# A change to a kernel

A Trainium2 kernel in raw Bass. Each change is traced through the code before it is run; then its result is given, and at the end why.

## The inputs

From the reference program:

~~~python
D_MODEL = 1024
BATCH = 1
SEQ = 256
DEPTH = 2
SC_GROUPS = 8
SC_WIDTH = 512
SC_WIDTH_CONV = 3
CF_GROUPS = 8
CF_WIDTH = 512
CF_WIDTH_CONV = 31
EV_IN = 3 * SC_WIDTH + 2 * CF_WIDTH
EV_OUT_IN = SC_WIDTH + CF_WIDTH
LRU_HEADS = 8
LRU_WIDTH = 512
LRU_BLOCK = LRU_WIDTH // LRU_HEADS
LRU_CONV = 4
LRU_C = 8.0
DIL_PATTERNS = ((128, 1), (512, 4), (2048, 16))
N_DIL_GROUPS = len(DIL_PATTERNS)
DIL_HEADS = 4
DIL_HEAD_DIM = 64
DIL_OUT = DIL_HEADS * DIL_HEAD_DIM
DIL_QKV = N_DIL_GROUPS * DIL_OUT
ATTN_BLOCK = 128
OD_IN = 2 * LRU_WIDTH + 3 * DIL_QKV
OD_OUT_IN = LRU_WIDTH + DIL_OUT
D_FF = 2816
FFN_CONV = 3
N_EVEN = (DEPTH + 1) // 2
N_ODD = DEPTH // 2
EPS = 1e-6
MIX_WIDTH = D_MODEL
POOL_WIDTH = MIX_WIDTH // 2
POOL_WINDOWS = (2, 4, 8, 16)
POOL_GROUPS = len(POOL_WINDOWS)
POOL_GC = POOL_WIDTH // POOL_GROUPS
N_HEADS = 4
QK_NOPE = 128
QK_ROPE = 64
V_HEAD = 128
QK_HEAD = QK_NOPE + QK_ROPE
MLA_WIDTH = N_HEADS * V_HEAD
Q_LORA = 384
KV_LORA = 256
Q_BLOCK = 128
def setup_inputs(seed=0):
    out = dict(first_inputs(seed))
    for name, value in second_inputs(seed + 1).items():
        if name != "x":
            out[name + "_2"] = value
    return out
def setup_inputs(seed=0):
    import zlib
    import numpy as np
    out = dict(_drawn_inputs(seed))
    spreads = {}
    factors = {'ev_cf_conv_b': 4.728,
     'ev_cf_ln_b': 8.0,
     'od_lru_conv_b': 3.863,
     'od_lru_ba': 32.679,
     'od_lru_bx': 8.0,
     'od_q_norm_g': 8.0,
     'od_k_norm_g': 8.0,
     'ffn_conv_b': 8.0,
     'ada_b_2': 6.86,
     'ffn1_norm_2': 8.0,
     'mix_norm_2': 6.043,
     'pool_scale_2': 6.293,
     'q_a_norm_2': 8.0,
     'kv_a_norm_2': 8.0,
     'ffn2_norm_2': 8.0}
    for name, (base, spread) in spreads.items():
        noise = np.random.default_rng([zlib.crc32(name.encode()), seed]).standard_normal(out[name].shape)
        drawn = base * np.exp(spread * noise) if base else spread * noise
        out[name] = __import__('jax').numpy.asarray(drawn.astype(out[name].dtype))
    for name, factor in factors.items():
        out[name] = (out[name] * factor).astype(out[name].dtype)
    return out
~~~

## The kernel

This version passes the check below. Parts that the changes do not touch are left out, as marked.

~~~python
from contextlib import ExitStack
import concourse.bass as bass
from concourse import mybir
F32 = mybir.dt.float32
F32R = mybir.dt.float32r
BF16 = mybir.dt.bfloat16
I32 = mybir.dt.int32
ALU = mybir.AluOpType
ACT = mybir.ActivationFunctionType
AX = mybir.AxisListType
P = 128
D = 1024
S = 256
KD = D // P
F = 2816
FB = 256
NFB = F // FB
EPS = 1e-6
NB = S // P
RAW = 3
SPL = 3
UNIT = 2048
ADA_RING = 4
N_ADA = 18
SC = CF = 512
TAPS = 31
LRU = 512
QKV = 768
QH, HN, HR, HV = 4, 128, 64, 128
# ... lines 30 to 75 left out
PCOL, NPG, PG_ROWS = place_params()
CONST = {}
def const_layout():
    at = 0
    for name, n in (("ident", P), ("mask", 3 * 2 * P), ("ones", P), ("headones", P), ("rot", P), ("cmask", 2 * P),
                    ("krdup", P), ("krrot", P), ("edge", 4 * 16), ("freq", 1), ("eps", 1), ("one", 1)):
        CONST[name] = (at, n)
        at += n
    return at
NCONST = const_layout()
def constants():
    import numpy as np
    c = np.zeros((P, NCONST), np.float32)
    def put(name, v):
        a, n = CONST[name]
        c[:v.shape[0], a:a + n] = v.reshape(v.shape[0], n)
# ... lines 92 to 94 left out
    steps = P + q - k
# ... lines 96 to 120 left out
    put("freq", np.tile(inv, 4)[:, None])
# ... lines 122 to 124 left out
class Steps:
    def __init__(self, eng, sem):
        self.eng, self.sem, self.n = eng, sem, 0
    def mark(self, ins):
        ins.then_inc(self.sem, 1)
        self.n += 1
        return self.n
    def wait(self, n):
        self.eng.wait_ge(self.sem, n)
    def link(self, ins):
        self.wait(self.mark(ins))
def stream():
    base, n = {}, 0
    for name, k in ([("ev_in", 10), ("ev_out", 4), ("ffn0", 33), ("od_in", 13), ("od_out", 4), ("ffn1", 33)]
                    + [(f"{s}{l}", k) for l in range(2) for s, k in
                       (("fa", 33), ("w_in", 5), ("q_b", 2), ("kv_b", 1), ("w_out", 4), ("fb", 33))]):
        base[name] = n
        n += k
    return base, n
U0, NUNITS = stream()
FFNS = ["ffn0", "ffn1", "fa0", "fb0", "fa1", "fb1"]
UNIT_SIZE = {}
# ... lines 147 to 151 left out
EV_ORDER = [6, 7, 8, 9, 0, 1, 2, 3, 4, 5]
OD_ORDER = list(range(13))
W_ORDER = [2, 3, 4, 0, 1]
FILL, _n = {}, 0
# ... lines 156 to 158 left out
    FILL[_name] = _n
    _n += _k
NORMS = ["mix0", "ffn0", "mix1", "ffn1", "fa0", "w0", "fb0", "fa1", "w1", "fb1", "final"]
ADA_SUMS = {"ffn0": 5, "ffn1": 4, "fa0": 5, "fb0": 4}
ADA_GAP = {"mix1": 5, "fa0": 4, "w0": 5, "fa1": 4}
ADA, ADA_AT, _a = {}, {}, 0
for (_ffn, _k), _name in zip(ADA_SUMS.items(), ADA_GAP):
    assert ADA_GAP[_name] == _k
    ADA_AT[_ffn] = ADA[_name] = _a
    _a += _k
assert _a == N_ADA
N_PAR = len(param_rows()) + 2
TWO_PI = 6.283185307179586
def two_pi_parts():
    import math
    parts, rest = [], TWO_PI
    for _ in range(3):
        e = math.floor(math.log2(rest)) - 7
        part = math.floor(rest / 2.0 ** e) * 2.0 ** e
        parts.append(part)
        rest -= part
    return parts + [rest]
def build(nc, A, const, out):
    ctx = ExitStack()
    with ctx:
        def sb(name, shape, dt=F32):
            return ctx.enter_context(nc.sbuf_tensor(name, shape, dt))
        def sem(name):
            return ctx.enter_context(nc.semaphore(name))
# ... lines 188 to 190 left out
        ada = sb("ada", [P, ADA_RING, D])
        X = sb("X", [P, KD, S])
        HH = sb("HH", [P, KD, S], F32R)
        HL = sb("HL", [P, KD, S], F32R)
        T = sb("T", [P, KD, S])
        Z = sb("Z", [P, 6672])
        AC = Z[:, 0:5 * D].rearrange("p (v d) -> p v d", d=D)
        WK = sb("WK", [P, 4608])
        FH = sb("FH", [P, 2, 2, S], F32R)
        FL = sb("FL", [P, 2, 2, S], F32R)
        PR = sb("PR", [P, NPG * P])
        MOD = sb("MOD", [P, N_ADA * KD])
        CN = sb("CN", [P, NCONST])
        GM = sb("GM", [P, 6, KD])
        HG = sb("HG", [P, 4, KD])
        CA = sb("CA", [P, KD])
        SM = sb("SM", [P, 48])
        COS = sb("COS", [P, S])
        SIN = sb("SIN", [P, S])
        RT = sb("RT", [P, 512])
        RS = sb("RS", [P, 512])
        ZB = sb("ZB", [P, P], BF16)
        PW = sb("PW", [P, 4, P])
        PX = WK[:, 4096:4608].rearrange("p (t c) -> p t c", c=P)
        PS = ctx.enter_context(nc.psum_tensor("PS", [P, 8, 512], F32))
        def bank(i, a=0, n=512, rows=slice(0, P)):
            return PS[rows, i, a:a + n]
        def banks(i, n):
            return PS[:, i:i + n, :].rearrange("p b c -> p (b c)")
        def cn(name, rows=P):
            a, n = CONST[name]
            return CN[0:rows, a:a + n]
        def pc(name, i=0, n=1):
            return PR[:, PCOL[name] + i:PCOL[name] + i + n]
        def cols(t, a, n, w=S):
            return t[:, a:a + n * w].rearrange("p (t s) -> p t s", s=w)
        def pairs(ap, w=S):
            return ap.rearrange("p (t s) -> p t s", s=w)
        def over(ap, n):
            return ap.unsqueeze(1).to_broadcast([ap.shape[0], n, ap.shape[1]])
        mask = cn("mask").rearrange("p (g k) -> p g k", g=3)
        x_in, const_in, par_in, pos_in = sem("x_in"), sem("const_in"), sem("par_in"), sem("pos_in")
        raw_in = [sem(f"raw_in{i}") for i in range(RAW)]
        hi_done = sem("hi_done")
        split_done = sem("split_done")
        w_used = sem("w_used")
        ada_in = [sem(f"ada_in{i}") for i in range(ADA_RING)]
        ada_sum = sem("ada_sum")
        ada_used = sem("ada_used")
        ada_out = sem("ada_out")
        aux_in = [sem(f"aux_in{i}") for i in range(3)]
        dv, av = sem("dv"), sem("av")
        x_ready = sem("x_ready")
        sq_ready = sem("sq_ready")
        stat, root = sem("stat"), sem("root")
        t_ready = sem("t_ready")
        hh_ready, h_ready = sem("hh_ready"), sem("h_ready")
        acc = sem("acc")
        g_first = sem("g_first")
        g_tap = sem("g_tap")
        g_act = sem("g_act")
        f_ready = sem("f_ready")
        fh_ready, fl_ready = sem("fh_ready"), sem("fl_ready")
        z_out = sem("z_out")
        o_done = sem("o_done")
        events = {}
        def ev(name):
            if name not in events:
                events[name] = sem("ev_" + name)
            return events[name]
        EV = {"U": 0, "V": 1144, "A": 2168, "B": 3192, "C": 4216, "P": 5240}
        OD = {"Q": 0, "K": 1536, "V": 3072, "X": 4608, "G": 5644}
        ML = {"C": 0, "KX": 1280, "QN": 1536, "QR": 2560, "KN": 3072, "KR": 4096, "V": 4352, "U": 5376}
# ... lines 264 to 306 left out
        def parts_of(n):
            c = UNIT_SIZE.get(n, UNIT)
            src = raw[:, n % RAW, 0:c]
            if n - U0["q_b0"] not in (0, 1) and n - U0["q_b1"] not in (0, 1):
                return [(lambda w: w[:, n % SPL, 0:c], src)]
            src = src.rearrange("p (k h c) -> p k h c", k=3, h=2)
            def place(a, m):
                return lambda w: w[:, n % SPL, 0:c].rearrange("p (k n) -> p k n", k=3)[:, :, a:a + 2 * m].rearrange(
                    "p k (h c) -> p k h c", h=2)
            return [(place(0, HN), src[:, :, :, 0:HN]), (place(2 * HN, HR), src[:, :, :, HN:HN + HR])]
        block = ctx.enter_context(nc.Block())
        @block.sync
        def _(sp):
            sp.dma_start(Z[:, 0:2048].rearrange("p (b d) -> p b d", b=NB),
                         A["x"][0].rearrange("(b p) d -> p b d", p=P)).then_inc(x_in, 16)
            def load(n, src, view, off=0):
                if n >= RAW:
                    sp.wait_ge(split_done, n - RAW + 1 + 6 * off)
                slot = raw[:, n % RAW, 0:UNIT_SIZE.get(n, UNIT)]
                sp.dma_start(view(slot), src).then_inc(raw_in[n % RAW], 16)
            def load_in(n0, w, order, width):
                w = w.rearrange("(k p) n -> p k n", p=P)
                k = w.shape[1]
                for i, pair in enumerate(order):
                    c = min(256, width - 256 * pair)
                    load(n0 + i, w[:, :, 256 * pair:256 * pair + c], lambda s: s.rearrange("p (k n) -> p k n", k=k))
            aw = A["ada_w_2"].rearrange("l (k p) n -> p l k n", p=P)
            def load_ada(step):
                g, k = divmod(step, KD)
                if step >= ADA_RING:
                    sp.wait_ge(ada_sum, step - ADA_RING + 1)
                l, v = divmod(g, N_ADA // 2)
                sp.dma_start(ada[:, step % ADA_RING], aw[:, l, k, v * D:(v + 1) * D]).then_inc(ada_in[step % ADA_RING], 16)
            def load_ffn(name, gate, up, down):
                n0 = U0[name]
                gate, up = (w.rearrange("(k p) n -> p k n", p=P) for w in (gate, up))
                down = down.rearrange("(j k p) n -> p j k n", k=2, p=P)
                def wide(n, w, j):
                    load(n, w[:, :, j * FB:(j + 1) * FB], lambda s: s.rearrange("p (k n) -> p k n", k=KD))
                def tall(n, j):
                    load(n, down[:, j:j + 1, :, :], lambda s: s.rearrange("p (j k n) -> p j k n", j=1, k=2))
                def ada_part(j, *ks):
                    if name in ADA_AT and 1 <= j <= 2 * ADA_SUMS[name]:
                        for k in ks:
                            load_ada(KD * ADA_AT[name] + 4 * (j - 1) + k)
# ... lines 352 to 365 left out
            load_in(U0["ev_out"], A["ev_w_out"][0], range(4), D)
            load_ffn("ffn0", A["ffn_w_gate"][0], A["ffn_w_up"][0], A["ffn_w_down"][0])
            load_in(U0["od_in"], A["od_w_in"][0], OD_ORDER, 3328)
            load_in(U0["od_out"], A["od_w_out"][0], range(4), D)
            load_ffn("ffn1", A["ffn_w_gate"][1], A["ffn_w_up"][1], A["ffn_w_down"][1])
            for l in range(2):
                load_ffn(f"fa{l}", A["ffn1_w_gate_2"][l], A["ffn1_w_up_2"][l], A["ffn1_w_down_2"][l])
# ... lines 373 to 378 left out
                     lambda s: s.rearrange("p (k n) -> p k n", k=2))
                load_in(U0[f"w_out{l}"], A["w_out_2"][l], range(4), D)
                load_ffn(f"fb{l}", A["ffn2_w_gate_2"][l], A["ffn2_w_up_2"][l], A["ffn2_w_down_2"][l])
            for b in range(NB):
                sp.wait_ge(ev("o_sb"), 2 * (b + 1))
                sp.dma_start(out[0].rearrange("(b p) d -> b p d", p=P)[b],
                             Z[:, b * D:(b + 1) * D]).then_inc(o_done, 16)
            sp.wait_ge(o_done, 16 * NB)
        @block.gpsimd
        def _(pool):
            pool.memset(ZB[:], 0.0).then_inc(ev("zeros"), 1)
            pool.memset(PW[:], 0.0).then_inc(ev("aux0"), 1)
            pool.memset(PX, 0.0).then_inc(ev("aux0"), 1)
            pool.wait_ge(ev("aux0"), 2)
            for h in range(8):
                for W, src in ((PW, A["od_lru_wa"]), (PX, A["od_lru_wx"])):
                    s = 64 * (h % 2)
                    pool.dma_start(W[s:s + 64, h // 2, s:s + 64], src[0, h]).then_inc(aux_in[0], 16)
            pool.wait_ge(ev("lru_gates"), 4)
            pool.dma_start(PW[:], A["pool_w_2"][0].rearrange("g c d -> c g d")).then_inc(aux_in[1], 16)
            pool.wait_ge(ev("pool_full"), 1)
            pool.dma_start(PW[:], A["pool_w_2"][1].rearrange("g c d -> c g d")).then_inc(aux_in[2], 16)
        @block.tensor
        def _(pe):
            mm = pe.matmul
            H, F = (HH, HL), (FH, FL)
            def product(dst, lhs, rhs, k_tiles, first=True, fill=None):
                order = [(k, a, b) for k in range(k_tiles) for a, b in ((0, 0), (0, 1), (1, 0))]
                if fill:
                    order = [(k, a, 0) for k in range(k_tiles) for a in (0, 1)] + [(k, 0, 1) for k in range(k_tiles)]
                for i, (k, a, b) in enumerate(order):
                    if fill and k % 2 == 0 and a == 0:
                        pe.wait_ge((hh_ready, h_ready)[b], FILL[fill] + k // 2 + 1)
                    last = mm(dst, lhsT=lhs(a, k), rhs=rhs(b, k), start=first and i == 0,
                              stop=first and i == len(order) - 1, skip_group_check=not first)
                return last
            def weights(n, k_tiles, off=0):
                pe.wait_ge(split_done, n + 1 + 6 * off)
                v = [w[:, n % SPL, 0:UNIT_SIZE.get(n, UNIT)].rearrange("p (k n) -> p k n", k=k_tiles)
                     for w in (wh, wl)]
                return lambda part, k, a, m: v[part][:, k, a:a + m]
            def ada_units(name):
                if ADA[name]:
                    pe.wait_ge(ada_out, ADA[name])
                pe.wait_ge(ada_sum, KD * (ADA[name] + ADA_GAP[name]))
                for a in range(ADA_GAP[name]):
                    for t in range(KD):
                        last = mm(bank(6, KD * a + t, 1), lhsT=AC[:, a, t * P:(t + 1) * P],
                                  rhs=cn("ones")[:, 0:1], start=True, stop=True)
                    last.then_inc(ada_used, 1)
            def norm(name):
                v = NORMS.index(name)
                for t in range(KD):
                    if t % 2 == 0:
                        pe.wait_ge(sq_ready, 4 * v + t // 2 + 1)
                    last = mm(bank(7, 0, S), lhsT=cn("ones"), rhs=cols(WK, 0, KD)[:, t, :],
                              start=t == 0, stop=t == KD - 1)
                last.then_inc(stat, 1)
                if name in ADA_GAP:
                    ada_units(name)
            def project(n, bk, k_tiles=KD, fill=None, token=False, narrow=P):
                w = weights(n, k_tiles)
                for m in range(2):
                    if token:
                        last = product(bank(bk, m * S, S), lambda p, k: H[p][:, k, m * P:(m + 1) * P],
                                       lambda p, k: w(p, k, 0, 256), k_tiles)
                    else:
                        c = narrow if m else P
                        last = product(bank(bk, m * S, S, slice(0, c)), lambda p, k: w(p, k, m * P, c),
                                       lambda p, k: H[p][:, k, :], k_tiles, fill=None if m else fill)
                last.then_inc(w_used, 1)
            def ffn(f, name):
                n0, fb = U0[FFNS[f]], f * NFB
                for i in range(4):
                    mm(pairs(bank(i), P), lhsT=ZB[:], rhs=over(ZB[:], 4), start=True, stop=False, skip_group_check=True)
                def wide(n, bk, off=0, fill=None):
                    w = weights(n, KD, off)
                    for m in range(2):
                        last = product(bank(bk, m * S, S), lambda p, k: w(p, k, m * P, P),
                                       lambda p, k: H[p][:, k, :], KD, fill=None if m else fill)
                    last.then_inc(w_used, 1)
                def down(n, par, j, off=0, ends=False):
                    w = weights(n, 2, off)
                    pe.wait_ge(fl_ready, j + (fb + 1))
                    for m in range(KD):
                        last = product(bank(m // 2, (m % 2) * S, S), lambda p, k: w(p, k, m * P, P),
                                       lambda p, k: F[p][:, par, k, :], 2, first=False)
                        if ends and m in (1, 3, 5):
                            last.then_inc(acc, 1)
                    last.then_inc(w_used, 1)
                wide(n0, 4, fill=name)
                if name in ADA_GAP:
                    pe.wait_ge(ada_out, ADA[name] + ADA_GAP[name])
                wide(n0 + 1, 6)
                with pe.Fori(0, 5) as i:
                    for b in range(2):
                        pe.wait_ge(f_ready, 2 * i + (fb + b + 1))
                        wide(n0 + 2 + 3 * b, 5 - b, i)
                        pe.wait_ge(f_ready, 2 * i + (fb + b + 2))
                        wide(n0 + 3 + 3 * b, 6, i)
                        down(n0 + 4 + 3 * b, b, 2 * i + b, i)
                down(n0 + 32, 0, NFB - 1, ends=True)
            def attend(st, l, rounds):
                R = len(rounds)
# ... lines 483 to 495 left out
                def turn(r):
                    rd = rounds[r]
                    pe.wait_ge(ev(st + "_probs"), l * R + r + 1)
                    if r and rd["pt"] == rounds[r - 1]["pt"]:
                        pe.wait_ge(ev(st + "_turned"), l * R + r)
                    flat = banks(rd["pt"], rd["ns"])
                    for c in range(rd["w"] * len(rd["heads"]) // P):
                        last = pe.transpose(flat[:, c * P:(c + 1) * P],
                                            WK[:, rd["S"] + c * P:rd["S"] + (c + 1) * P], cn("ident"))
                    last.then_inc(ev(st + "_pt"), 1)
                def values(r):
                    rd = rounds[r]
                    pe.wait_ge(ev(st + "_turned"), l * R + r + 1)
                    if r and rd["o"] == rounds[r - 1]["o"]:
                        pe.wait_ge(ev(st + "_taken"), l * R + r)
                    for dst, chain in rd["values"]:
                        for i, (v, c) in enumerate(chain):
                            last = mm(dst, lhsT=v, rhs=WK[:, rd["PT"] + c * P:rd["PT"] + (c + 1) * P],
                                      start=i == 0, stop=i == len(chain) - 1)
                    last.then_inc(ev(st + "_o"), 1)
# ... lines 516 to 547 left out
            def qk_stat(i):
                pe.wait_ge(z_out, 10 + 4 + i + 1)
                if i:
                    pe.wait_ge(ev("qk_root"), i)
                mm(bank(7), lhsT=cn("headones"), rhs=WK[:, (i % 2) * 512:(i % 2 + 1) * 512],
                   start=True, stop=True).then_inc(ev("qk_stat"), 1)
# ... lines 554 to 585 left out
            for l in range(2):
# ... lines 587 to 599 left out
                for i in range(2):
                    w = weights(U0[f"q_b{l}"] + i, 3)
                    if i == 0:
                        pe.wait_ge(h_ready, FILL[f"cqn{l}"] + 1)
                    hq = lambda p, k: H[p][:, k, :]
                    for a in range(2):
# ... lines 606 to 655 left out
        def _(act):
            A_ = act.activation
            act.dma_start(CN[:], const).then_inc(const_in, 16)
            for name, src, index, rows in param_rows():
# ... lines 660 to 670 left out
                act.dma_start(dst, v.rearrange("(t p) -> t p", p=P)).then_inc(par_in, 16)
            act.dma_start(RS[:, S:2 * S].bitcast(I32), A["positions_2"].to_broadcast([P, S])).then_inc(pos_in, 16)
            def hi(n, off=0):
                if n >= NUNITS:
                    return
                act.wait_ge(raw_in[n % RAW], 16 * (n // RAW + 1) + 16 * (6 // RAW) * off)
                if n >= SPL:
                    act.wait_ge(w_used, n - SPL + 1 + 6 * off)
                for dst, src in parts_of(n):
                    last = A_(dst(wh), src, ACT.Copy)
                last.then_inc(hi_done, 1)
            def norm(name, shift=None, deferred=None):
                v = NORMS.index(name)
                for i in range(4):
                    act.wait_ge(x_ready, 4 * v + i + 1)
                    A_(cols(WK, 0, KD)[:, 2 * i:2 * i + 2, :], X[:, 2 * i:2 * i + 2, :], ACT.Square).then_inc(sq_ready, 1)
                act.wait_ge(stat, v + 1)
                A_(RT[:, 0:S], bank(7, 0, S), ACT.Sqrt, scale=1.0 / D, bias=cn("eps")).then_inc(root, 1)
                if name == "final":
                    return
                for c in range(4):
                    act.wait_ge(t_ready, 4 * v + c + 1)
                    if shift is None:
                        A_(HH[:, 2 * c:2 * c + 2, :], T[:, 2 * c:2 * c + 2, :], ACT.Copy).then_inc(hh_ready, 1)
                    else:
                        for t in (2 * c, 2 * c + 1):
                            last = A_(HH[:, t, :], T[:, t, :], ACT.Identity, bias=MOD[:, shift + t:shift + t + 1])
                        last.then_inc(hh_ready, 1)
                if deferred is not None:
                    hi(deferred)
            def fill(chunks, ready):
                for c in range(chunks):
                    ready(c)
                    A_(HH[:, 2 * c:2 * c + 2, :], T[:, 2 * c:2 * c + 2, :], ACT.Copy).then_inc(hh_ready, 1)
            def out_units(n0):
                for u in range(3):
                    hi(n0 + u + 3)
            def ffn(f):
                n0, fb, conv = U0[FFNS[f]], f * NFB, f < 2
                def part(j, par, ng, nu, nd, off=0):
                    C = WK[:, par * 512:(par + 1) * 512]
                    gate = 4 + par
                    act.wait_ge(w_used, ng + 1 + 6 * off)
                    if not (isinstance(j, int) and j == 0):
                        act.wait_ge(f_ready, j + fb)
                    if conv:
                        for m in range(2):
                            c = PCOL[f"fcw{f}"] + 2 * 22 + m
                            b = PCOL[f"fcb{f}"] + m
                            last = A_(C[:, m * S:(m + 1) * S], bank(gate, m * S, S), ACT.Identity,
                                      scale=PR[:, bass.ds(2 * j + c, 1)], bias=PR[:, bass.ds(2 * j + b, 1)])
                        last.then_inc(g_first, 1)
                    else:
                        A_(C, bank(gate), ACT.Silu).then_inc(g_act, 1)
                    hi(ng + 3, off)
                    if conv:
                        act.wait_ge(g_tap, 4 * j + (4 * fb + 4))
                        A_(C, C, ACT.Silu).then_inc(g_act, 1)
                    hi(nu + 3, off)
                    act.wait_ge(f_ready, j + (fb + 2))
                    A_(FH[:, par].rearrange("p t s -> p (t s)"), WK[:, 1024 + par * 512:1536 + par * 512],
                       ACT.Copy).then_inc(fh_ready, 1)
                    if nd is not None:
                        hi(nd + 3, off)
                part(0, 0, n0, n0 + 1, None)
                last = f == len(FFNS) - 1
                with act.Fori(0, 4 if last else 5) as i:
                    for b in range(2):
                        part(2 * i + (1 + b), 1 - b, n0 + 2 + 3 * b, n0 + 3 + 3 * b, n0 + 4 + 3 * b, i)
                if last:
                    for b in range(2):
                        part(9 + b, 1 - b, n0 + 26 + 3 * b, n0 + 27 + 3 * b, n0 + 28 + 3 * b)
            def softmax(st, l, rounds):
                R = len(rounds)
                def exps(r):
                    rd = rounds[r]
                    act.wait_ge(ev(st + "_max"), l * R + r + 1)
                    c = 16 + 16 * (r % 2)
                    for i in range(len(rd["heads"])):
                        s = WK[:, rd["S"] + i * rd["w"]:rd["S"] + (i + 1) * rd["w"]]
                        last = A_(s, s, ACT.Exp, bias=SM[:, c + 4 + i:c + 5 + i], scale=rd["scale"],
                                  accum_out=SM[:, c + 8 + i:c + 9 + i])
                        last.then_inc(ev(st + "_exp"), 1)
                def turned(r):
                    rd = rounds[r]
                    act.wait_ge(ev(st + "_pt"), l * R + r + 1)
                    if r and rd["PT"] == rounds[r - 1]["PT"]:
                        act.wait_ge(ev(st + "_o"), l * R + r)
                    n = rd["w"] * len(rd["heads"])
                    A_(WK[:, rd["PT"]:rd["PT"] + n], banks(rd["pt"], rd["ns"])[:, 0:n],
                       ACT.Copy).then_inc(ev(st + "_turned"), 1)
# ... lines 762 to 764 left out
            act.wait_ge(ev("par_out"), NPG)
            A_(CA[:], pc("c", 0, 8), ACT.Silu).then_inc(ev("silu_c"), 1)
            act.wait_ge(const_in, 16)
            norm("mix0")
# ... lines 769 to 795 left out
            def ready(c):
                if c < 2:
                    act.wait_ge(ev("y_sc"), 2 * c + 2)
                else:
                    act.wait_ge(ev("y_cf"), 2 * c - 2)
# ... lines 801 to 806 left out
            def lru_tanh(t):
                act.wait_ge(ev("lru_gates"), t + 1)
                b = 4 + t % 2
                A_(T[:, 4 + t, :], bank(b, 0, S), ACT.Tanh, scale=0.5, bias=SM[:, t:t + 1])
                A_(WK[:, 1024 + t * S:1024 + (t + 1) * S], bank(b, S, S), ACT.Tanh, scale=0.5,
                   bias=SM[:, 4 + t:5 + t]).then_inc(ev("lru_tanh"), 1)
            def lru_decay(t):
                act.wait_ge(ev("lru_tanh"), t + 1)
                A_(T[:, 4 + t, :], T[:, 4 + t, :], ACT.Tanh, scale=SM[:, 8 + t:9 + t],
                   bias=SM[:, 8 + t:9 + t]).then_inc(ev("lru_decay"), 1)
# ... lines 817 to 852 left out
            def taken(r):
                rd = rounds[r]
                act.wait_ge(ev("dil_o"), r + 1)
                t = rd["heads"][0] // 2
                n = len(rd["heads"]) // 2
                A_(T[:, 4 + t:4 + t + n, rd["b"] * P:(rd["b"] + 1) * P],
                   PS[:, 7, t * P:(t + n) * P].rearrange("p (t s) -> p t s", s=P), ACT.Copy).then_inc(ev("dil_taken"), 1)
# ... lines 860 to 868 left out
            def ready(c):
                if c < 2:
                    act.wait_ge(ev("y_lru"), 2 * c + 2)
                else:
                    act.wait_ge(ev("dil_taken"), 3)
# ... lines 874 to 916 left out
                def taken(r):
                    rd = rounds[r]
                    act.wait_ge(ev("mla_o"), 2 * l + r + 1)
                    A_(T[:, 4:8, r * P:(r + 1) * P], pairs(bank(rd["o"]), P), ACT.Copy).then_inc(ev("mla_taken"), 1)
# ... lines 921 to 926 left out
                def ready(c):
                    if c < 2:
                        act.wait_ge(ev("y_pool"), 4 * l + 2 * c + 2)
                    else:
                        act.wait_ge(ev("mla_taken"), 2 * l + 2)
# ... lines 932 to 942 left out
        def _(dve):
            own = Steps(dve, dv)
            tt, ts, stt = dve.tensor_tensor, dve.tensor_scalar, dve.scalar_tensor_tensor
            def lo(n, off=0):
                if n >= NUNITS:
                    return
                dve.wait_ge(hi_done, n + 1 + 6 * off)
                for dst, src in parts_of(n):
                    last = tt(dst(wl), src, dst(wh).bitcast(F32), ALU.subtract)
                last.then_inc(split_done, 1)
            def ada_read(name):
                at, n = ADA[name], ADA_GAP[name]
                dve.wait_ge(ada_used, n + at)
                m = MOD[:, KD * at:KD * (at + n)]
                tt(m, bank(6, 0, KD * n), m, ALU.add).then_inc(ada_out, n)
            def norm(name, gain, shift=None, deferred=None, then=None):
                v = NORMS.index(name)
                for t in range(KD):
                    dve.wait_ge(x_ready, 4 * v + t // 2 + 1)
                    own.mark(ts(T[:, t, :], X[:, t, :], gain(t), None, ALU.mult))
                scaled = own.n
                dve.wait_ge(root, v + 1)
                own.link(dve.reciprocal(RS[:, 0:S], RT[:, 0:S]))
                own.wait(scaled)
                def chunk(c):
                    t = T[:, 2 * c:2 * c + 2, :]
                    tt(t, t, over(RS[:, 0:S], 2), ALU.mult).then_inc(t_ready, 1)
                def rest(c):
                    dve.wait_ge(hh_ready, FILL[name] + c + 1)
                    dve.wait_ge(t_ready, 4 * v + c + 1)
                    if shift is None:
                        tt(HL[:, 2 * c:2 * c + 2, :], T[:, 2 * c:2 * c + 2, :], HH[:, 2 * c:2 * c + 2, :].bitcast(F32),
                           ALU.subtract).then_inc(h_ready, 1)
                    else:
                        for t in (2 * c, 2 * c + 1):
                            last = stt(HL[:, t, :], T[:, t, :], MOD[:, shift + t:shift + t + 1],
                                       HH[:, t, :].bitcast(F32), ALU.add, ALU.subtract)
                        last.then_inc(h_ready, 1)
                chunk(0)
                chunk(1)
                if name == "final":
                    chunk(2)
                    chunk(3)
                    return
                rest(0)
                chunk(2)
                rest(1)
                chunk(3)
                rest(2)
                rest(3)
                if deferred is not None:
                    lo(deferred)
                if name in ADA_GAP:
                    ada_read(name)
            def fill(name, chunks, ready):
                for c in range(chunks):
                    ready(c)
                    dve.wait_ge(hh_ready, FILL[name] + c + 1)
                    tt(HL[:, 2 * c:2 * c + 2, :], T[:, 2 * c:2 * c + 2, :], HH[:, 2 * c:2 * c + 2, :].bitcast(F32),
                       ALU.subtract).then_inc(h_ready, 1)
            def residual(i, gate):
                if gate is None:
                    x = X[:, 2 * i:2 * i + 2, :]
                    tt(x, pairs(bank(i)), x, ALU.add).then_inc(x_ready, 1)
                    return
                for t in (2 * i, 2 * i + 1):
                    last = stt(X[:, t, :], bank(i, (t % 2) * S, S), gate(t), X[:, t, :], ALU.mult, ALU.add)
                last.then_inc(x_ready, 1)
            def out_units(n0, gate=None):
                for u in range(4):
                    dve.wait_ge(w_used, n0 + u + 1)
                    residual(u, gate)
                    if u < 3:
                        lo(n0 + u + 3)
            def ada_step(at, off, k):
                step = KD * at + k
                dve.wait_ge(ada_in[k % ADA_RING], 16 * (step // ADA_RING + 1) + 16 * (KD // ADA_RING) * off)
                total, w = Z[:, bass.ds(off * D, D)], ada[:, k % ADA_RING]
                if k == 0:
                    ins = ts(total, w, CA[:, 0:1], None, ALU.mult)
                else:
                    dve.wait_ge(ada_sum, KD * off + step)
                    ins = stt(total, w, CA[:, k:k + 1], total, ALU.mult, ALU.add)
                ins.then_inc(ada_sum, 1)
            def ffn(f, gate=None):
                n0, fb, conv = U0[FFNS[f]], f * NFB, f < 2
                sums = ADA_SUMS.get(FFNS[f], 0)
                def part(j, par, ng, nu, nd, off=0, ks=()):
                    def ada_some(i):
                        for k in ks[i]:
                            ada_step(ADA_AT[FFNS[f]], off, k)
                    ks = ks or ((), (), ())
                    C = WK[:, par * 512:(par + 1) * 512]
                    G = WK[:, 1024 + par * 512:1024 + (par + 1) * 512]
                    if conv:
                        dve.wait_ge(g_first, j + (fb + 1))
                        for k in (1, 0):
                            d = 2 - k
                            for m in range(2):
                                w = PCOL[f"fcw{f}"] + k * 22 + m
                                if k == 0:
                                    dve.wait_ge(g_tap, 4 * j + (4 * fb + m + 1))
                                stt(C[:, m * S + d:(m + 1) * S], bank(4 + par, m * S, S - d),
                                    PR[:, bass.ds(2 * j + w, 1)], C[:, m * S + d:(m + 1) * S],
                                    ALU.mult, ALU.add).then_inc(g_tap, 1)
                    lo(ng + 3, off)
                    ada_some(0)
                    dve.wait_ge(g_act, j + (fb + 1))
                    dve.wait_ge(w_used, nu + 1 + 6 * off)
                    tt(G, bank(6), C, ALU.mult).then_inc(f_ready, 1)
                    lo(nu + 3, off)
                    ada_some(1)
                    dve.wait_ge(fh_ready, j + (fb + 1))
                    tt(FL[:, par].rearrange("p t s -> p (t s)"), G, FH[:, par].rearrange("p t s -> p (t s)").bitcast(F32),
                       ALU.subtract).then_inc(fl_ready, 1)
                    if nd is not None:
                        lo(nd + 3, off)
                    ada_some(2)
                part(0, 0, n0, n0 + 1, None)
                steps = [((4 * b,), (4 * b + 1,), (4 * b + 2, 4 * b + 3)) if sums else () for b in range(2)]
                n = sums or (4 if f == len(FFNS) - 1 else 5)
                with dve.Fori(0, n) as i:
                    for b in range(2):
                        part(2 * i + (1 + b), 1 - b, n0 + 2 + 3 * b, n0 + 3 + 3 * b, n0 + 4 + 3 * b, i, steps[b])
                if n == 4:
                    for b in range(2):
                        part(9 + b, 1 - b, n0 + 26 + 3 * b, n0 + 27 + 3 * b, n0 + 28 + 3 * b)
                for i in range(4):
                    if i < 3:
                        dve.wait_ge(acc, 3 * f + i + 1)
                    else:
                        dve.wait_ge(w_used, n0 + 33)
                    residual(i, gate)
            def attention(st, l, rounds):
                R = len(rounds)
                def masked(r):
                    rd = rounds[r]
                    n, w = len(rd["heads"]), rd["w"]
                    c = n * w
                    dve.wait_ge(ev(st + "_scores"), l * R + r + 1)
                    if r >= 2:
                        dve.wait_ge(ev(st + "_pt"), l * R + r - 1)
                    flat = banks(rd["s"], rd["ns"])[:, 0:c]
                    s = WK[:, rd["S"]:rd["S"] + c]
                    if st == "dil":
                        m = mask[:, :, P:2 * P] if rd["b"] == 0 else mask
                        kk = m.shape[2]
                        if rd["b"] == 0:
                            shape = lambda a: a.rearrange("p (h g k) -> p h g k", h=n, k=kk)
                            m = m.unsqueeze(1).to_broadcast([P, n, 3, kk])
                        else:
                            shape = lambda a: a.rearrange("p (h k) -> p h k", h=n)
                            m = cn("mask").unsqueeze(1).to_broadcast([P, n, 3 * kk])
                        ins = tt(shape(s), shape(flat), m, ALU.add)
                    else:
                        m = cn("cmask")[:, 2 * P - w:2 * P].unsqueeze(1).to_broadcast([P, n, w])
                        ins = tt(pairs(s, w), pairs(flat, w), m, ALU.add)
                    ins.then_inc(ev(st + "_masked"), 1)
                    dve.wait_ge(ev(st + "_masked"), l * R + r + 1)
                    c = 16 + 16 * (r % 2)
                    own.link(dve.tensor_reduce(SM[:, c:c + n], pairs(s, w), AX.X, ALU.max))
                    ts(SM[:, c + 4:c + 4 + n], SM[:, c:c + n], -rd["scale"], None, ALU.mult).then_inc(ev(st + "_max"), 1)
                def exps(r):
                    return sum(len(x["heads"]) for x in rounds) * l + sum(len(x["heads"]) for x in rounds[:r + 1])
                def probs(r):
                    rd = rounds[r]
                    n, w = len(rd["heads"]), rd["w"]
                    dve.wait_ge(ev(st + "_exp"), exps(r))
                    c = 16 + 16 * (r % 2)
                    own.link(dve.reciprocal(SM[:, c + 12:c + 12 + n], SM[:, c + 8:c + 8 + n]))
                    for i in range(n):
                        s = WK[:, rd["S"] + i * w:rd["S"] + (i + 1) * w]
                        last = ts(s, s, SM[:, c + 12 + i:c + 13 + i], None, ALU.mult)
                    last.then_inc(ev(st + "_probs"), 1)
# ... lines 1117 to 1132 left out
            U = cols(Z, EV["U"], 4, 30 + S)
            V = cols(Z, EV["V"], 4)
# ... lines 1135 to 1151 left out
            top = 3.1415925
            ts(r, r, top, -top, ALU.min, ALU.max).then_inc(ev("angles"), 1)
            ts(r2, r2, top, -top, ALU.min, ALU.max).then_inc(ev("angles"), 1)
            lo(n0 + 3)
            lo(n0 + 4)
# ... lines 1157 to 1164 left out
            for k in range(TAPS):
                for t in range(4):
# ... lines 1167 to 1172 left out
                    if k == TAPS - 1:
                        ins.then_inc(ev("cf_conv"), 1)
                    else:
                        marks.append(own.mark(ins))
                if k % 4 == 3 and due:
                    lo(due.pop(0))
            dve.wait_ge(w_used, n0 + 10)
            own.wait(padded)
            SP_ = cols(Z, EV["P"], 4, 2 + S)
# ... lines 1182 to 1185 left out
            C = cols(Z, EV["C"], 4)
            marks = []
            for k in range(3):
                for t in range(4):
                    w = pc("scw", 4 * k + t)
                    if k == 0:
                        marks.append(own.mark(ts(C[:, t, :], SP_[:, t, 0:S], w, None, ALU.mult)))
                    else:
                        own.wait(marks[4 * (k - 1) + t])
                        marks.append(own.mark(stt(C[:, t, :], SP_[:, t, k:k + S], w, C[:, t, :], ALU.mult, ALU.add)))
            for t in range(4):
                own.wait(marks[-4 + t])
                tt(T[:, t, :], C[:, t, :], cols(Z, EV["B"], 4)[:, t, :], ALU.mult).then_inc(ev("y_sc"), 1)
            dve.wait_ge(ev("ln_sum"), 1)
            Dv = cols(Z, EV["A"], 4)
            stt(Dv, over(bank(7, 0, S), 4), -1.0 / CF, V, ALU.mult, ALU.add).then_inc(ev("ln_diff"), 1)
            def ready(c):
                if c < 2:
                    dve.wait_ge(ev("y_sc"), 2 * c + 2)
                else:
                    dve.wait_ge(ev("y_cf"), 2 * c - 2)
            dve.wait_ge(ev("ln_diff"), 1)
            dve.wait_ge(ev("ln_root"), 1)
            own.link(dve.reciprocal(RS[:, 0:S], RT[:, 0:S]))
            tt(Dv, Dv, over(RS[:, 0:S], 4), ALU.mult).then_inc(ev("ln_normed"), 1)
            fill("y_ev", 4, ready)
            out_units(U0["ev_out"])
            norm("ffn0", lambda t: pc("ffnn0", t), deferred=U0["ffn0"] + 2)
            dve.wait_ge(ev("silu_c"), 1)
            ffn(0)
            norm("mix1", lambda t: pc("mixn1", t), deferred=U0["od_in"] + 2)
            n0 = U0["od_in"]
            XP = cols(Z, OD["X"], 4, 3 + S)
            own.mark(dve.memset(XP[:, :, 0:3], 0.0))
            for i, name in enumerate(("lba", "lbx")):
                own.mark(ts(SM[:, 4 * i:4 * i + 4], pc(name, 0, 4), 0.5, None, ALU.mult))
            own.mark(ts(SM[:, 12:13], pc("qng"), 0.125, None, ALU.mult))
            e, z, z2, p = (SM[:, 32 + 4 * i:36 + 4 * i] for i in range(4))
            lam = pc("lam", 0, 4)
            stt(e, lam, -1.0, lam, ALU.mult, ALU.max).then_inc(ev("lam_abs"), 1)
            dve.wait_ge(ev("lam_exp"), 1)
            own.link(ts(z, e, 2.0, None, ALU.add))
            own.link(dve.reciprocal(z, z))
            own.link(tt(z, z, e, ALU.mult))
            own.link(tt(z2, z, z, ALU.mult))
            own.link(ts(p, z2, 1.0 / 15, 1.0 / 13, ALU.mult, ALU.add))
            for d in (11, 9, 7, 5, 3, 1):
                own.link(tt(p, p, z2, ALU.mult))
                own.link(ts(p, p, 1.0 / d, None, ALU.add))
            own.link(tt(p, p, z, ALU.mult))
            own.link(ts(z, lam, -1.0, 0.0, ALU.mult, ALU.max))
            own.link(stt(p, p, 2.0, z, ALU.mult, ALU.add))
            ts(SM[:, 8:12], p, 2.0, None, ALU.mult).then_inc(ev("lru_cols"), 1)
            lo(n0 + 3)
            lo(n0 + 4)
# ... lines 1241 to 1243 left out
            for k in range(4):
                for t in range(4):
                    w = pc("lcw", 4 * k + t)
                    if k == 0:
                        ins = ts(T[:, t, :], XP[:, t, 0:S], w, pc("lcb", t), ALU.mult, ALU.add)
                    else:
                        own.wait(marks[4 * (k - 1) + t])
                        ins = stt(T[:, t, :], XP[:, t, k:k + S], w, T[:, t, :], ALU.mult, ALU.add)
                    if k == 3:
                        ins.then_inc(ev("lru_xc"), 1)
                    else:
                        marks.append(own.mark(ins))
# ... lines 1256 to 1259 left out
            def qk_norm(i):
                dve.wait_ge(ev("qk_root"), i + 1)
                own.link(dve.reciprocal(RS[:], RT[:]))
                z = Z[:, OD["Q"] + 512 * i:][:, 0:512]
                stt(z, z, SM[:, 12:13] if i < 3 else pc("kng"), RS[:], ALU.mult, ALU.mult).then_inc(ev("qk_n"), 1)
            TP, XC = T[:, 4:8, :].rearrange("p t s -> p (t s)"), T[:, 0:4, :].rearrange("p t s -> p (t s)")
            TI, SQ, Q = WK[:, 1024:2048], WK[:, 2048:3072], WK[:, 3072:4096]
# ... lines 1267 to 1304 left out
            def ready(c):
                if c < 2:
                    dve.wait_ge(ev("y_lru"), 2 * c + 2)
                else:
                    dve.wait_ge(ev("dil_taken"), 3)
# ... lines 1310 to 1313 left out
            for l in range(2):
                m0 = 72 * l
                def gain_cols(i):
                    own.mark(stt(GM[:, 3 * l + i, :], MOD[:, m0 + 24 * i + 8:m0 + 24 * i + 16], 1.0,
                                 pc(f"n{i + 1}{l}", 0, KD), ALU.add, ALU.mult))
                def half_cols(i):
                    own.mark(ts(HG[:, 2 * l + i, :], MOD[:, m0 + 16 + 48 * i:m0 + 24 + 48 * i], 0.5, None, ALU.mult))
# ... lines 1321 to 1335 left out
                UP = cols(Z, ML["U"], 4, 16 + S)
# ... lines 1337 to 1341 left out
                ZC = cols(Z, ML["C"], 5)
                for t in range(5):
                    c, g = (0, pc(f"qa{l}", t)) if t < 3 else (S, pc(f"kva{l}", t - 3))
                    stt(ZC[:, t, :], ZC[:, t, :], g, RS[:, c:c + S], ALU.mult, ALU.mult).then_inc(ev("mq_normed"), 1)
                lo(n0 + 7)
                dve.wait_ge(hh_ready, FILL[f"cqn{l}"] + 1)
                dve.wait_ge(ev("mq_normed"), 5 * l + 5)
                tt(HL[:, 0:5, :].rearrange("p t s -> p (t s)"), Z[:, 0:1280],
                   HH[:, 0:5, :].rearrange("p t s -> p (t s)").bitcast(F32), ALU.subtract).then_inc(h_ready, 1)
                dve.wait_ge(ev("pool_in"), 2 * l + 2)
                WA, WB = cols(WK, 0, 4, 16 + S), cols(WK, 1088, 4, 16 + S)
# ... lines 1353 to 1358 left out
                for g in range(4):
                    W = (WA, WB)[g % 2]
# ... lines 1361 to 1363 left out
                for g in range(4):
                    W = (WA, WB)[g % 2]
# ... lines 1366 to 1369 left out
                KR = Z[:, ML["KR"]:ML["KR"] + S]
# ... lines 1371 to 1392 left out
                def ready(c):
                    if c < 2:
                        dve.wait_ge(ev("y_pool"), 4 * l + 2 * c + 2)
                    else:
                        dve.wait_ge(ev("mla_taken"), 2 * l + 2)
# ... lines 1398 to 1402 left out
INS = ["x", "mix_norm_g", "ffn_norm_g", "ev_w_in", "ev_sc_conv_w", "ev_cf_conv_w", "ev_cf_conv_b", "ev_cf_ln_g",
# ... lines 1404 to 1409 left out
def kernel(**inputs):
# ... lines 1411 to 1417 left out
    dram = {name: nc.dram_tensor(name, a.shape, mybir.dt.from_np(a.dtype), kind="ExternalInput").ap()
            for name, a in arrays.items()}
    out = nc.dram_tensor("out", (1, S, D), F32, kind="ExternalOutput").ap()
# ... lines 1421 to 1424 left out
~~~

## The check

Each version is built for the chip and then run in the instruction-level simulator with its race detector on. The run must end, and the outputs must be finite and agree with the reference within bounds. A version can fail by a data race, a semaphore race, a deadlock, NaN or inf, wrong values, a read of memory that it has not written, or a refusal by the build. The simulator fills memory that was never written with NaN and refuses most reads of bytes that still belong to an earlier tile.

## Change 1, to the kernel above

~~~diff
--- before.py
+++ after.py
@@ -236,6 +236,7 @@
         w_used = sem("w_used")
         ada_in = [sem(f"ada_in{i}") for i in range(ADA_RING)]
         ada_sum = sem("ada_sum")
+        ada_mul = sem("ada_mul")
         ada_used = sem("ada_used")
         ada_out = sem("ada_out")
         aux_in = [sem(f"aux_in{i}") for i in range(3)]
@@ -394,10 +395,32 @@
                 for W, src in ((PW, A["od_lru_wa"]), (PX, A["od_lru_wx"])):
                     s = 64 * (h % 2)
                     pool.dma_start(W[s:s + 64, h // 2, s:s + 64], src[0, h]).then_inc(aux_in[0], 16)
+            def vectors(name):
+                pool.wait_ge(h_ready, FILL[name] + 4)
+                if ADA_AT[name]:
+                    pool.wait_ge(ada_used, ADA_AT[name])
+                for i in range(ADA_SUMS[name]):
+                    total = AC[:, i]
+                    for k in range(KD):
+                        step = KD * (ADA_AT[name] + i) + k
+                        w, c = ada[:, k % ADA_RING], CA[:, k:k + 1].to_broadcast([P, D])
+                        pool.wait_ge(ada_in[k % ADA_RING], 16 * (step // ADA_RING + 1))
+                        if k == 0:
+                            pool.tensor_tensor(total, w, c, ALU.mult).then_inc(ada_sum, 1)
+                            continue
+                        pool.tensor_tensor(w, w, c, ALU.mult).then_inc(ada_mul, 1)
+                        pool.wait_ge(ada_mul, step - step // KD)
+                        pool.wait_ge(ada_sum, step)
+                        pool.tensor_tensor(total, w, total, ALU.add).then_inc(ada_sum, 1)
+            pool.wait_ge(ev("silu_c"), 1)
+            vectors("ffn0")
             pool.wait_ge(ev("lru_gates"), 4)
             pool.dma_start(PW[:], A["pool_w_2"][0].rearrange("g c d -> c g d")).then_inc(aux_in[1], 16)
+            vectors("ffn1")
+            vectors("fa0")
             pool.wait_ge(ev("pool_full"), 1)
             pool.dma_start(PW[:], A["pool_w_2"][1].rearrange("g c d -> c g d")).then_inc(aux_in[2], 16)
+            vectors("fb0")
         @block.tensor
         def _(pe):
             mm = pe.matmul
@@ -1014,24 +1037,9 @@
                     residual(u, gate)
                     if u < 3:
                         lo(n0 + u + 3)
-            def ada_step(at, off, k):
-                step = KD * at + k
-                dve.wait_ge(ada_in[k % ADA_RING], 16 * (step // ADA_RING + 1) + 16 * (KD // ADA_RING) * off)
-                total, w = Z[:, bass.ds(off * D, D)], ada[:, k % ADA_RING]
-                if k == 0:
-                    ins = ts(total, w, CA[:, 0:1], None, ALU.mult)
-                else:
-                    dve.wait_ge(ada_sum, KD * off + step)
-                    ins = stt(total, w, CA[:, k:k + 1], total, ALU.mult, ALU.add)
-                ins.then_inc(ada_sum, 1)
             def ffn(f, gate=None):
                 n0, fb, conv = U0[FFNS[f]], f * NFB, f < 2
-                sums = ADA_SUMS.get(FFNS[f], 0)
-                def part(j, par, ng, nu, nd, off=0, ks=()):
-                    def ada_some(i):
-                        for k in ks[i]:
-                            ada_step(ADA_AT[FFNS[f]], off, k)
-                    ks = ks or ((), (), ())
+                def part(j, par, ng, nu, nd, off=0):
                     C = WK[:, par * 512:(par + 1) * 512]
                     G = WK[:, 1024 + par * 512:1024 + (par + 1) * 512]
                     if conv:
@@ -1046,24 +1054,20 @@
                                     PR[:, bass.ds(2 * j + w, 1)], C[:, m * S + d:(m + 1) * S],
                                     ALU.mult, ALU.add).then_inc(g_tap, 1)
                     lo(ng + 3, off)
-                    ada_some(0)
                     dve.wait_ge(g_act, j + (fb + 1))
                     dve.wait_ge(w_used, nu + 1 + 6 * off)
                     tt(G, bank(6), C, ALU.mult).then_inc(f_ready, 1)
                     lo(nu + 3, off)
-                    ada_some(1)
                     dve.wait_ge(fh_ready, j + (fb + 1))
                     tt(FL[:, par].rearrange("p t s -> p (t s)"), G, FH[:, par].rearrange("p t s -> p (t s)").bitcast(F32),
                        ALU.subtract).then_inc(fl_ready, 1)
                     if nd is not None:
                         lo(nd + 3, off)
-                    ada_some(2)
                 part(0, 0, n0, n0 + 1, None)
-                steps = [((4 * b,), (4 * b + 1,), (4 * b + 2, 4 * b + 3)) if sums else () for b in range(2)]
-                n = sums or (4 if f == len(FFNS) - 1 else 5)
+                n = 4 if f == len(FFNS) - 1 else 5
                 with dve.Fori(0, n) as i:
                     for b in range(2):
-                        part(2 * i + (1 + b), 1 - b, n0 + 2 + 3 * b, n0 + 3 + 3 * b, n0 + 4 + 3 * b, i, steps[b])
+                        part(2 * i + (1 + b), 1 - b, n0 + 2 + 3 * b, n0 + 3 + 3 * b, n0 + 4 + 3 * b, i)
                 if n == 4:
                     for b in range(2):
                         part(9 + b, 1 - b, n0 + 26 + 3 * b, n0 + 27 + 3 * b, n0 + 28 + 3 * b)
@@ -1211,7 +1215,6 @@
             fill("y_ev", 4, ready)
             out_units(U0["ev_out"])
             norm("ffn0", lambda t: pc("ffnn0", t), deferred=U0["ffn0"] + 2)
-            dve.wait_ge(ev("silu_c"), 1)
             ffn(0)
             norm("mix1", lambda t: pc("mixn1", t), deferred=U0["od_in"] + 2)
             n0 = U0["od_in"]
~~~

### Trace

1. The diff, in order.
 - A new semaphore `ada_mul`.
 - The gpsimd block gains `vectors(name)`. It reads `ada`, `CA` and `AC` (columns 0 to 5120 of `Z`), writes `ada` and `AC`, waits on `h_ready`, `ada_used`, `ada_in`, `ada_mul`, `ada_sum`, and increments `ada_mul` and `ada_sum`. Calls come in the order ffn0, ffn1, fa0, fb0, around the two later `PW` loads, with a wait on `silu_c` first.
 - The vector engine loses `ada_step`, `ada_some`, `steps`, and the `silu_c` wait before `ffn(0)`.
 - Its loop count becomes 4 for the last feed-forward block and 5 otherwise.

2. Constants. `ADA_SUMS` is 5, 4, 5, 4, so `ADA_AT` is ffn0 0, ffn1 5, fa0 9, fb0 14. The consumers in `ADA` are mix1 0, fa0 5, w0 9, fa1 14, with gaps 5, 4, 5, 4. There are 18 vectors and 144 steps.

3. Semaphore counts in `vectors`.
 - Step 0: wait `ada_in[0]` at 16, multiply into `total`, `ada_sum` 1.
 - Step 1: wait `ada_in[1]` at 16, multiply in place, `ada_mul` 1. The wait is `step - step // KD` = 1, then `ada_sum` >= 1, then add, `ada_sum` 2.
 - Step 7: `ada_mul` wait 7, `ada_sum` wait 7, which becomes 8.
 - Step 9: the `ada_mul` wait is 9 - 1 = 8, and the multiplies issued are 7 + 1 = 8.
 - Step 71: 71 - 8 = 63; nine vectors of seven multiplies give 63.
 - Step 143: 143 - 17 = 126 = 18 * 7.
 Every awaited count is reachable and includes the very multiply needed.

4. Is the gpsimd read-after-write safe? The Trainium skill's GPSIMD page says consecutive Pool instructions are not a barrier between the cores. Here the add reads `w` only after `pool.wait_ge(ada_mul, ...)` and reads `total` only after `pool.wait_ge(ada_sum, step)`. Both producers are thus waited on by completion. The `k == 0` multiply has no such wait, but writes a different `total` row and another ring slot than the preceding add. Each core takes its share of that add first, so the increments arrive in order.

5. Ring slots. SP waits `ada_sum >= step - ADA_RING + 1` before refilling. Step 4 refills slot 0 at `ada_sum` 1, after step 0's multiply. Step 5 refills slot 1 at 2, reached only by step 1's add. Had `ada_sum` been on the multiply, the refill would overwrite a product still wanted; it is on the add, so not. Step 40 waits 37, after step 36. The arrival count is `16 * (step // ADA_RING + 1)`: step 40, slot 0, the 11th load, 176. One load per slot is in flight, since the prior one was consumed.

6. First reader of `CA`. ACT writes it with `.then_inc(ev("silu_c"), 1)`; `pool.wait_ge(ev("silu_c"), 1)` precedes all vectors. The printed vector code used `CA` only in the removed `ada_step`, so its removed wait has no other visible client.

7. Question: may gpsimd write `Z` while an earlier phase still uses it? Formerly vector program order helped. Now `pool.wait_ge(h_ready, FILL[name] + 4)` demands all four `rest` chunks of that block's norm. Those follow `out_units`, which waits for the output product, which needs the `fill` of y_ev or its like, after the last `y_cf`, `dil_taken` or `mla_taken`. For ffn0, `Dv` in `Z` is consumed before `y_cf`. For ffn1 and fb0, the value matrices in `Z` are read before `dil_o` and `mla_o`, which feed those takes. `h_ready` has only vector-engine increments in order. Parts of attention are left out, but the printed gates order the phases.

8. Overwriting `AC` while PE reads it: vectors("ffn1") waits `ada_used` 5, produced by mix1; fa0 waits 9 = 5 + 4; fb0 waits 14 = 5 + 4 + 5. ffn0 needs none. The h_ready wait alone would not cover fa0, since PE's `ada_units` runs alongside that norm; the 9 does.

9. Later writers over `AC`. The `XP` memset at column 4608 lies inside vector 4 (4096 to 5120). It follows `norm("mix1")`, whose `ada_read` waits `ada_used` 5; PE reached that only after `ada_sum` 40. So gpsimd write, PE read, memset are chained. ACT writes of projection outputs follow PE products, issued after `ada_units` in PE's queue. The w0 phase has the same gate at 14.

10. Deadlock through queue order on gpsimd? vectors("ffn0") needs only the ffn0 norm and SP loads. The `lru_gates` wait then belongs to the odd mixer, after ffn0. The first `pool_w_2` load is issued before vectors("ffn1"), and `pool_full` belongs to layer 0's mixer, after fa0 and before fb0. w0 needs fa0's vectors, already done without `pool_full`. No cycle.

11. Can SP block? At ffn1, j = 1 loads steps 40 to 43, waiting 37 to 40, already met. j = 2's step 44 waits 41, which needs the ffn1 norm. That norm needs at most early ffn1 units through `out_units` (`n0 + 5`, the second ffn1 unit), issued for j = 0. For ffn0, step 4 waits 1 and behaves alike. Part of `load_ffn` is left out, so its exact interleaving rests on `ada_part`'s bound `1 <= j`.

12. Loop count. ffn1 and fb0 now run five trips in place of four plus a static tail. Trip i = 4 gives parts 9 and 10, with unit waits such as `w_used` at `nu + 1 + 24`, equal to the tail's `n0 + 27`. `lo` reaches units `n0 + 33` and `n0 + 34`, the next wide units; the slot is the same since 24 is divisible by 3, and `parts_of` takes the size of a wide or tall unit, 2048, matching ones from `fa0` and `fa1`. ACT already runs five there. The last block keeps 4, so the bound `n >= NUNITS` is tested on true numbers.

13. Operands. All are SBUF fp32 tensor-tensor multiply and add with a step-0 broadcast of `CA`; no PSUM operand goes to gpsimd. The Trainium skill's GPSIMD page describes such elementwise work as slower than VectorE, a matter of time. Multiply then add rounds by an ulp at most in each step, negligible.

14. Forecast. The riskiest access is gpsimd's write of `AC` against PE's reads, closed by `pool.wait_ge(ada_used, ADA_AT[name])` with the `h_ready` gate; the in-place `w` is closed by `ada_sum` on the add. No fault is found; the remaining doubt is in left-out lines. The version is expected to pass.

Verdict before the run: it passes the check (chance of passing: 88 in 100).

### Result

The version passed the check. It also gave the right result on a Trainium2 chip.

## Why change 1 passed

A near version failed with a data race:

~~~text
RaceCondition: Single-core race (core 0)
WRITE(Z) without proper synchronization with prior op READ(Z) which is PE instruction #4836, but this WRITE is only synchronized with PE instructions through #4835.
Prior Instruction I-4320 :  PE Matmult wait:S[ada_sum]>=72 out=[dt.float32@PS_set+3072:[[4096, 128], [1, 1]]] in=[dt.float32@CN_set+896:[[1859, 128], [1, 1]], dt.float32@Z_set:[[6672, 128], [1, 128]]] start_tensor_calc=True stop_tensor_calc=True tile_size=(128, 128) tile_position=(0, 0) 
[cut]
~~~

From that version to this one:

~~~diff
--- before.py
+++ after.py
@@ -398,4 +398,6 @@
             def vectors(name):
                 pool.wait_ge(h_ready, FILL[name] + 4)
+                if ADA_AT[name]:
+                    pool.wait_ge(ada_used, ADA_AT[name])
                 for i in range(ADA_SUMS[name]):
                     total = AC[:, i]
~~~

The place most easily broken is `vectors("fa0")` rewriting `AC` while TensorE still reads the ffn1 vectors. In PE's `norm("fa0")`, `last.then_inc(stat, 1)` comes before `ada_units(name)`. `root`, the norm's later chunks and `h_ready` all descend from that `stat`, so `pool.wait_ge(h_ready, FILL[name] + 4)` proves the statistics matmuls done and says nothing about the `AC` reads after them.

The near version had only that gate. Its message names a matmult waiting `ada_sum` >= 72, which is `KD * (5 + 4)` in `ada_units("fa0")`, writing PS offset 3072 (bank 6, column 0) and reading `Z` from column 0: `a = 0`, `t = 0`. Synchronization reached PE #4835, likely the `stat` matmul, and not #4836. The writer is cut off; likely it is gpsimd's first `total` write.

The added `pool.wait_ge(ada_used, ADA_AT[name])` waits for 9, five increments from mix1 and four from fa0, each on the last matmul of a vector. The rule, from the code and the message: a write on another engine than the reader needs a wait that descends from the last read, not from an earlier instruction of that reader. The in-place products are also guarded: the add waits on `ada_mul` and `ada_sum`, and SP refills on `ada_sum`, which only the `k == 0` multiply and the add raise.

The trace in hindsight. The forecast was right. Step 8 decided it: it says the `h_ready` gate "would not cover fa0" and that "the 9 does", which is what the near run shows. One false count, in step 12: "`w_used` at `nu + 1 + 24`, equal to the tail's `n0 + 27`". With `nu` = n0 + 3 the wait is n0 + 28, and the tail's is n0 + 28 too; n0 + 27 is the tail's unit. The conclusion stands. Step 4 is also loose where it says that the `k == 0` multiply writes "another ring slot": that multiply writes only `total` and reads slot 0, and the preceding add only reads its slot 3, so the two still do not conflict. Step 13's "an ulp at most" was a guess; the pass settles that the outputs stay within bounds, not that figure. Steps 7 and 11 rested in part on left-out lines of attention and `load_ffn`; the simulator and the chip run gave no fault there.

To carry over. When work that overwrites a shared buffer moves to another engine, check that its wait descends from the last read of the old contents; here a gate derived from `stat` missed the matmuls issued just after it, and `ada_used` covered them.
